# A change to a kernel

A Trainium2 kernel in raw Bass. Each change is traced through the code before it is run; then its result is given, and at the end why.

## The inputs

From the reference program:

~~~python
D_MODEL = 1024
BATCH = 1
SEQ = 256
DEPTH = 1
HEAD_DIM = 64
BLK = 128
A_GROUPS = ((128, 1), (512, 4), (2048, 16))
A_HEADS = 4
B_Q_HEADS = 8
B_KV_HEADS = 2
B_WINDOW = 128
C_HEADS = 4
N_BRANCH = 3
NUM_BUCKETS = 32
MAX_DISTANCE = max(w for w, _ in A_GROUPS)
D_FF = 4 * D_MODEL
CONV_WIDTH = 3
EPS = 1e-6
A_WIDTH = A_HEADS * HEAD_DIM
B_WIDTH = B_Q_HEADS * HEAD_DIM
C_WIDTH = C_HEADS * HEAD_DIM
B_GROUP = B_Q_HEADS // B_KV_HEADS
N_A_GROUP_HEADS = len(A_GROUPS) * A_HEADS
N_BIAS_HEADS = N_A_GROUP_HEADS + B_Q_HEADS
A_QKV_COLS = 3 * N_A_GROUP_HEADS * HEAD_DIM
B_Q_COLS = B_WIDTH
B_KV_COLS = 2 * B_KV_HEADS * HEAD_DIM
C_QKV_COLS = 3 * C_WIDTH
GATE_COLS = N_BRANCH * D_MODEL
OFF_B_Q = A_QKV_COLS
OFF_B_KV = OFF_B_Q + B_Q_COLS
OFF_C = OFF_B_KV + B_KV_COLS
OFF_GATE = OFF_C + C_QKV_COLS
IN_COLS = OFF_GATE + GATE_COLS
SCALE = HEAD_DIM ** -0.5
DEPTH_2 = 2
NA_HEADS = 8
GQA_Q_HEADS = 8
GQA_KV_HEADS = 2
GRID_W = 64
NA_WIN_ROWS = 8
NA_WIN_COLS = 16
def setup_inputs(seed=0):
    out = dict(first_inputs(seed))
    for name, value in second_inputs(seed + 1).items():
        if name != "x":
            out[name + "_2"] = value
    return out
def setup_inputs(seed=0):
    import zlib
    import numpy as np
    out = dict(_drawn_inputs(seed))
    spreads = {}
    factors = {'sinks': 4.972,
     'conv_b': 3.249,
     'norm_mix_2': 8.0,
     'gate_bias_2': 8.0,
     'qk_norm_2': 8.0,
     'na_rpb_2': 6.713,
     'swa_sink_2': 8.0,
     'norm_ffn_2': 8.0}
    for name, (base, spread) in spreads.items():
        noise = np.random.default_rng([zlib.crc32(name.encode()), seed]).standard_normal(out[name].shape)
        drawn = base * np.exp(spread * noise) if base else spread * noise
        out[name] = __import__('jax').numpy.asarray(drawn.astype(out[name].dtype))
    for name, factor in factors.items():
        out[name] = (out[name] * factor).astype(out[name].dtype)
    return out
~~~

## The kernel

This version passes the check below. Parts that the changes do not touch are left out, as marked.

~~~python
from contextlib import ExitStack, contextmanager
from itertools import product as product_of, zip_longest
import numpy as np
import concourse.bass as bass
from concourse import mybir
F32 = mybir.dt.float32
F32R = mybir.dt.float32r
BF16 = mybir.dt.bfloat16
U32 = mybir.dt.uint32
ACT = mybir.ActivationFunctionType
ALU = mybir.AluOpType
AX = mybir.AxisListType
# ... lines 13 to 62 left out
PH = 8
# ... lines 64 to 92 left out
def wait_alone(eng, sem, value, passed):
    eng.wait_ge(sem, value)
    eng.sem_inc(passed, 1)
class Chain:
    def __init__(self, eng, sem):
        self.eng, self.sem, self.base, self.n = eng, sem, 0, 0
# ... lines 99 to 103 left out
    def link(self, ins):
        self.step(ins)
        self.sync()
# ... lines 107 to 113 left out
        before = self.base + self.n
# ... lines 115 to 119 left out
def view(ap, *dims):
    return bass.AP(tensor=ap.tensor, offset=ap.offset, ap=[list(ap.ap[0])] + [list(d) for d in dims])
def build(nc, x_in, wstream, consts, bands, par1, par2, na_bias, experts, out):
    ctx = ExitStack()
    with ctx:
        def sb(name, shape, dt=F32):
            return ctx.enter_context(nc.sbuf_tensor(name, shape, dt))
        def sem(name):
            return ctx.enter_context(nc.semaphore(name))
# ... lines 129 to 136 left out
        SMALL = sb("small", [P, 512])
# ... lines 138 to 152 left out
        before = CONST[:, C_BM:C_BM + S]
# ... lines 154 to 200 left out
        negm, sums, rsum = ([SMALL[:, at + 8 * turn:at + 8 * turn + 8] for turn in range(2)] for at in (224, 240, 256))
# ... lines 202 to 211 left out
        tsq, tshare, tstd, trstd, eps_col = SMALL[:, 320:323], SMALL[:, 324:325], SMALL[:, 326:328], SMALL[:, 328:330], SMALL[:, 330:331]
        fsq, fshare, fstd, frstd = SMALL[:, 332:336], SMALL[:, 336:338], SMALL[:, 338:340], SMALL[:, 340:342]
        HB = D // 2
        def bank(b, n=1):
            return ps[:, b * 512:(b + n) * 512]
        def two(t, b):
            return t[:, 2 * b:2 * b + 2, :].rearrange("p c n -> p (c n)")
        x0_loaded, x1_loaded, ident_loaded, const_loaded, par1_loaded, bias_loaded = sem("x0_loaded"), sem("x1_loaded"), sem("ident_loaded"), sem("const_loaded"), sem("par1_loaded"), sem("bias_loaded")
        w_landed = [sem(f"w_landed{i}") for i in range(SLOTS)]
        held_landed = [sem(f"held_landed{i}") for i in PQ_HELD]
        half_done, squares1 = sem("half_done"), sem("squares1")
        w_hi, w_lo = sem("w_hi"), sem("w_lo")
        gates_on = sem("gates_on")
        heads_hi, heads_lo, mt_hi, mt_lo = sem("heads_hi"), sem("heads_lo"), sem("mt_hi"), sem("mt_lo")
        ff_prod, ff_hi = sem("ff_prod"), sem("ff_hi")
        proj_taken = sem("proj_taken")
        lproj_taken = sem("layer_proj_taken")
        merged = sem("merged")
        wo_taken = sem("wo_taken")
        br_taken = sem("branch_taken")
        zeroed = sem("zeroed")
# ... lines 233 to 241 stand in the diff
        out_stored = sem("out_stored")
        gains1_loaded, gains2_loaded, par2_loaded, na_loaded = sem("gains1_loaded"), sem("gains2_loaded"), sem("par2_loaded"), sem("na_loaded")
        qk_normed, turned_parts = sem("qk_normed"), sem("turned_parts")
        qksq_ready, qkvar_ready, qkstd_ready, qk_ready = sem("qksq_ready"), sem("qkvar_ready"), sem("qkstd_ready"), sem("qk_ready")
        sq_early, var_early = sem("squares_early"), sem("variance_early")
        sc_done, sc_ready = sem("sc_done"), sem("sc_ready")
        topd_ready, texp_ready, routed, gates_ready = sem("topd_ready"), sem("texp_ready"), sem("routed"), sem("gates_ready")
        g_landed = [sem(f"g_landed{i}") for i in range(RING)]
        slot_used = [sem(f"slot_used{i}") for i in range(RING)]
        dots_ready, gelu_ready, w_ready, diag_ready = sem("dots_ready"), sem("gelu_ready"), sem("w_ready"), sem("diag_ready")
        acc_ready = sem("acc_ready")
        first_query, first_scored, first_taken = sem("first_query"), sem("first_scored"), sem("first_taken")
        first_rows = sem("first_rows")
        x_left = sem("x_left_half")
        tile_squared, tile_share, tile_root, tile_rstd, tile_diag = sem("tile_squared"), sem("tile_left_share"), sem("tile_root"), sem("tile_rstd"), sem("tile_diag")
        tile_turned, turned_hi, turned_lo = sem("tile_turned"), sem("tile_turned_hi"), sem("tile_turned_lo")
        pool_passed, dve_passed = sem("pool_waits_passed"), sem("dve_waits_passed")
        class Norm:
            def __init__(self, name):
                self.sq = sem(name + "_squares")
                self.var = sem(name + "_var")
                self.std = sem(name + "_std")
                self.rstd = sem(name + "_rstd")
                self.hn = sem(name + "_normed")
                self.xp = sem(name + "_transposed")
                self.hi = sem(name + "_hi")
                self.hT = sem(name + "_hT")
# ... lines 269 to 293 left out
        def norm_dve_rstd(dve, nm, l, split=None):
# ... lines 295 to 304 left out
            nc.vector.reciprocal(rstd, std).then_inc(nm.rstd, 1)
# ... lines 306 to 354 left out
        def norm_dve_post(dve, ch, nm, gained, split=None):
# ... lines 356 to 383 left out
        def tile_scaled(dve, l, t):
            dve.wait_ge(tile_root, l * TT + t + 1)
            nc.vector.reciprocal(trstd[:, t:t + 1], tstd[:, t:t + 1]).then_inc(tile_rstd, 1)
# ... lines 387 to 410 left out
        def split_hi(act, n, at=0):
# ... lines 412 to 421 left out
        def split_lo(dve, n, at=0):
# ... lines 423 to 425 left out
        def split_pe(pe, n, at=0):
# ... lines 427 to 429 left out
        class At:
            def __init__(self, i, halves, held_turns=0):
                self.layer, self.halves, self.landed = i, i * halves, i * (16 * (halves // SLOTS - held_turns))
# ... lines 433 to 440 left out
        def group_fm(pe, g, b, at=0, parts=(range(KC),), also=None, done=0):
# ... lines 442 to 452 left out
        def half_fm(pe, n, b, h, at=0):
# ... lines 454 to 457 left out
        def half_tok(pe, n, b, h, at=0, also=None):
            if h == 0:
                nc.tensor.matmul(bank(b), ZERO[:, 0:P], ZERO[:, :], start=True, stop=False)
            w = split_pe(pe, n, at)
            for t in range(TT):
                for c in range(h * HC, (h + 1) * HC):
                    if also and t == 0:
                        also(c)
                    ins = product(ps[:, b * 512 + t * GC:b * 512 + (t + 1) * GC], feat(c, t * P, P), cols(w, c % HC * GC, GC),
                                  False, c == KC - 1 and t == TT - 1)
            ins.then_inc(half_done, 1)
        def group_tok(pe, g, b, at=0, also=None):
            for h in range(2):
                half_tok(pe, 2 * g + h, b, h, at, also)
        def pair_tok(pe, n, b, at, also=None):
            for i in range(4):
                w = split_pe(pe, n + i, at)
                if also:
                    also(i)
                for t in range(TT):
                    for c in (2 * i, 2 * i + 1):
# ... lines 479 to 486 stand in the diff
                self.lows = 0
                for b in batches:
                    b.turns = turns_of(b)
                    self.lows += len(b.turns) - 1
                    b.low = self.lows
        class Batch:
            def __init__(self, at, fill, rows, width, q, col, kind, bias=None, sink=None):
                self.at, self.fill, self.rows, self.width, self.q, self.col = at, fill, rows, width, q, col
                self.kind, self.bias, self.sink = kind, bias, sink
                self.n = len(rows)
                self.wide = width + (sink is not None)
                self.blocks = self.n * width // P
                self.copies = -(-self.blocks // 4)
                self.fills = self.copies + 1
                self.values = fill + self.copies
                self.turn = at % 2
                self.direct = False
                self.L = LG[self.turn][:, 0:self.n * self.wide].rearrange("p (n w) -> p n w", n=self.n)
                self.ps = ps[:, 0:self.n * width].rearrange("p (n w) -> p n w", n=self.n)
        def turns_of(b):
            places = []
            for r, (pieces, _) in enumerate(b.rows):
                at = r * b.width
# ... lines 510 to 513 left out
            for side in product_of((0, HD), repeat=4):
# ... lines 515 to 517 left out
                plans.append((sum(max(len(low), len(high)) for low, high in halves), len(halves), halves))
            best = min(plans, key=lambda plan: plan[:2])
            return [[x for pair in zip_longest(low, high) for x in pair if x] for low, high in best[2]]
        def scores_pe(pe, A, b, l=0):
            if b.at:
                pe.wait_ge(A.logits, l * A.batches + b.at)
            for turn, places in enumerate(b.turns):
                if turn:
                    ins.then_inc(A.low, 1)
                    pe.wait_ge(A.low, l * A.lows + b.low)
                for _, at, q, k in places:
                    ins = nc.tensor.matmul(ps[:, at:at + k.shape[-1]], q, k, start=True, stop=True)
            ins.then_inc(A.scores, 1)
        def transposes_pe(pe, A, fill, sources, l, fills=None):
            for f in fills or range(-(-len(sources) // 4)):
                n = fill + f
                if n >= 2:
                    pe.wait_ge(A.pTt, l * A.fills + n - 1)
                for j, src in enumerate(sources[4 * f:4 * f + 4]):
                    ins = nc.tensor.transpose(ps[:, (4 + n % 2) * 512 + j * P:(4 + n % 2) * 512 + (j + 1) * P], src, ident)
                ins.then_inc(A.pTr, 1)
        def transposed_dve(dve, A, fill, count, dst, l, fills=None):
            for f in fills or range(-(-count // 4)):
                n, m = fill + f, min(4, count - 4 * f)
                dve.wait_ge(A.pTr, l * A.fills + n + 1)
                nc.vector.tensor_copy(dst[:, 4 * f * P:(4 * f + m) * P], ps[:, (4 + n % 2) * 512:(4 + n % 2) * 512 + m * P]).then_inc(A.pTt, 1)
        def probs_pe(pe, A, b, fills, l=0):
            per = b.width // P
            far = (min(4 * fills[-1] + 4, b.blocks) - 1) // per >= b.n // 2
            pe.wait_ge(A.probs, 2 * (l * A.batches + b.at) + (2 if far else 1))
            transposes_pe(pe, A, b.fill, [b.L[:, r, k * P:(k + 1) * P] for r in range(b.n) for k in range(per)], l, fills)
        def values_pe(pe, A, b, l=0):
            per = b.width // P
            out = bank(4 + b.values % 2)
            for j in range(b.n // 2):
                pe.wait_ge(A.pTt, l * A.fills + b.fill + max(b.copies - 1, -(-(2 * j + 2) * per // 4)))
                for k in range(per):
                    for side in range(2):
                        r = 2 * j + side
                        ins = nc.tensor.matmul(out[side * HD:(side + 1) * HD, j * P:(j + 1) * P], b.rows[r][1][k], PT[:, r * per + k, :],
                                               start=k == 0, stop=k == per - 1)
            ins.then_inc(A.pTr, 1)
        def logits_dve(dve, ch, A, b, l=0):
            if b.sink is not None:
                ch.step(nc.vector.tensor_copy(b.L[:, :, b.width:], b.sink.unsqueeze(2)))
            dve.wait_ge(A.scores, l * A.batches + b.at + 1)
            src, dst, bias = b.ps, b.L[:, :, 0:b.width], b.bias
            if len(bias.shape) == 3 and bias.shape[1] != b.n:
                src = ps[:, 0:b.n * b.width].rearrange("p (n w) -> p n w", n=bias.shape[1])
                dst = LG[b.turn][:, 0:b.n * b.width].rearrange("p (n w) -> p n w", n=bias.shape[1])
            ch.link(nc.vector.scalar_tensor_tensor(out=dst, in0=src, scalar=SCALE, in1=bias,
                                                   op0=ALU.mult, op1=ALU.add))
            nc.vector.tensor_reduce(negm[b.turn][:, 0:b.n], b.L, AX.X, ALU.max, negate=True).then_inc(A.logits, 1)
        def probs_act(act, A, b, half, l=0):
            if half == 0:
                act.wait_ge(A.logits, l * A.batches + b.at + 1)
# ... lines 574 to 588 stand in the diff
            return slice(b.col // P, b.col // P + b.n // 2), slice(b.q * P, (b.q + 1) * P)
        def heads_out(b):
            return bank(4 + b.values % 2)[:, 0:b.n * HD].rearrange("p (c n) -> p c n", n=P)
        def heads_act(act, A, b, l=0):
            act.wait_ge(A.pTr, l * A.fills + b.values + 1)
            nc.scalar.activation(FH[:, *heads_of(b)], heads_out(b), ACT.Copy).then_inc(heads_hi, 1)
        def heads_dve(dve, ch, A, b, l=0):
            if b.direct:
                dve.wait_ge(heads_hi, A.hi_before + l * (A.early + 2) + A.early + b.direct)
                nc.vector.tensor_tensor(FL[:, *heads_of(b)], heads_out(b), FH[:, *heads_of(b)], ALU.subtract).then_inc(A.pTt, 1)
            else:
                dve.wait_ge(A.pTr, l * A.fills + b.values + 1)
                nc.vector.tensor_copy(OT[:, *heads_of(b)], heads_out(b)).then_inc(A.pTt, 1)
        beta, keeps = LG, HN
        def stick_act(act, A, b):
            act.wait_ge(A.scores, b.at + 1)
            n = b.n * b.width
            nc.scalar.activation(beta[b.turn][:, 0:n], ps[:, 0:n], ACT.Sigmoid, scale=SCALE)
            nc.scalar.activation(keeps[:, b.turn, 0:n], ps[:, 0:n], ACT.Sigmoid, scale=-SCALE).then_inc(A.logits, 1)
        def stick_dve(dve, ch, A, b):
            n, w = b.n * b.width, b.width
            prod = Y.rearrange("p t d -> p (t d)")[:, 8:8 + b.n * (w + 1)].rearrange("p (n w) -> p n w", n=b.n)
            zeros = Y.rearrange("p t d -> p (t d)")[:, 1100:1100 + w]
            ch.step(nc.vector.memset(prod[:, :, w:], 1.0))
            ch.step(nc.vector.memset(zeros, 0.0))
            dve.wait_ge(A.logits, b.at + 1)
            k3 = keeps[:, b.turn, 0:n].rearrange("p (n w) -> p n w", n=b.n)
            mask = not_before[:, S - w:S]
            ch.link(nc.vector.tensor_tensor(k3, k3, view(mask, [0, b.n], [1, w]), ALU.max))
            for r in range(b.n):
                ch.step(nc.vector.tensor_tensor_scan(prod[:, r, 0:w][:, ::-1], k3[:, r, ::-1], zeros, 1.0,
                                                     ALU.mult, ALU.add))
            ch.sync()
            b3 = beta[b.turn][:, 0:n].rearrange("p (n w) -> p n w", n=b.n)
            ch.link(nc.vector.tensor_tensor(b3, b3, prod[:, :, 1:], ALU.mult))
            mask = before[:, S - w:S]
            nc.vector.tensor_tensor(b3, b3, view(mask, [0, b.n], [1, w]), ALU.mult).then_inc(A.probs, 2)
        def straight(batches):
            batches[-2].direct, batches[-1].direct = 1, 2
        def heads_parts(eng, A, b, l=0):
            for f in range(A.early):
                if eng is nc.scalar:
                    eng.wait_ge(A.pTt, l * A.fills + b.fill)
                    nc.scalar.activation(two(FH, f), two(OT, f), ACT.Copy).then_inc(heads_hi, 1)
                else:
                    eng.wait_ge(heads_hi, A.hi_before + l * (A.early + 2) + f + 1)
                    nc.vector.tensor_tensor(two(FL, f), two(OT, f), two(FH, f), ALU.subtract).then_inc(heads_lo, 1)
        def early_branch_pe(pe, A, b, g0, chunks, l=0, at=0):
            pe.wait_ge(heads_lo, A.lo_before + l * A.early + -(-len(chunks) // 2))
            for h in range(2):
                first_branch(pe, 2 * g0 + h, 0, h, chunks, at)
        def first_branch(pe, n, b, h, chunks, at):
            w = split_pe(pe, n, at)
            for c in chunks:
                product(ps[:, b * 512 + h * S:b * 512 + (h + 1) * S], cols(w, c * P, P), feat(c, 0, S), c == chunks[0], c == chunks[-1])
        def branches_pe(pe, A, fill, g0, parts, l=0, at=0):
            pe.wait_ge(heads_lo, A.lo_before + (l + 1) * A.early)
            pe.wait_ge(A.pTt, l * A.fills + fill)
            for g in range(BR):
                if g >= 2:
                    pe.wait_ge(br_taken, g - 1 if isinstance(at, int) else l * BR + BR + g - 1)
                group_fm(pe, g0 + g, 3 * (g % 2), at, parts=parts, done=(2, 1, 0, 0)[g])
        def merge_act(act, A, fill, g0, l=0, at=0):
# ... lines 652 to 660 left out
        def merge_dve(dve, ch, A, fill, g0, n_br, gates, l=0, at=0):
            dve.wait_ge(*gates)
            done = 0 if isinstance(at, int) else l * BR + BR
            def merge(g):
# ... lines 665 to 677 left out
                for j in range(1, n_br):
                    ins = nc.vector.tensor_tensor(dst, dst, tmp[:, (j - 1) * 512:j * 512], ALU.add)
                    if j < n_br - 1:
                        ch.link(ins)
# ... lines 682 to 716 left out
        batches1 = []
        def add1(**kw):
            batches1.append(Batch(len(batches1), sum(b.fills for b in batches1), **kw))
        def half(tile3, c, h, sl):
            return tile3[HD * h:HD * (h + 1), c, sl]
        def rows_a(heads, q):
            rows = []
            for h in heads:
                hs = [(g * A_H + h) for g in range(A_G)]
                rows.append(([(half(aqT, j // 2, j % 2, slice(q * P, (q + 1) * P)),
                               half(akT, j // 2, j % 2, slice(0, (q + 1) * P))) for j in hs],
                             [av[:, k, j * HD:(j + 1) * HD] for j in hs for k in range(q + 1)]))
            return rows
        a_blocks = biasA.rearrange("p h g w -> p (h g) w")
        add1(rows=rows_a(range(4), 0), width=3 * P, q=0, col=0, kind="softmax", bias=a_blocks[:, :, P:S])
        for h in (0, 2):
            add1(rows=rows_a((h, h + 1), 1), width=3 * S, q=1, col=h * HD, kind="softmax",
                 bias=a_blocks[:, 3 * h:3 * h + 6, :])
        for q in range(TT):
            rows = [([(half(bqT, h % 4, h // 4, slice(q * P, (q + 1) * P)),
                       bkT[HD * (h // 4):HD * (h // 4 + 1), 0:(q + 1) * P])],
                     [bv[:, k, HD * (h // 4):HD * (h // 4 + 1)] for k in range(q + 1)]) for h in range(B_H)]
            add1(rows=rows, width=(q + 1) * P, q=q, col=A_H * HD, kind="softmax",
                 bias=biasB[:, :, (1 - q) * P:S], sink=PAR[:, P_SK:P_SK + B_H])
        for q in range(TT):
            rows = [([(half(cqT, h // 2, h % 2, slice(q * P, (q + 1) * P)),
                       half(ckT, h // 2, h % 2, slice(0, (q + 1) * P)))],
                     [cv[:, k, h * HD:(h + 1) * HD] for k in range(q + 1)]) for h in range(C_H)]
# ... lines 745 to 751 stand in the diff
            order = []
            for b in batches[1:]:
                past = batches[b.at - 1]
                order += [("N", past, 0), ("S", b)] + ([("V", batches[b.at - 2])] if b.at > 1 else []) + [("N", past, 1)] + turned(past)
            return order + [("N", batches[-1], 0)]
        def last_steps(batches):
            b, last = batches[-2:]
            c = last.copies
            middle = [("T", last, range(1, c - 1))] if c > 2 else []
            return [("N", last, 1), ("O", b), ("V", b), ("T", last, range(1)), ("P", b)] + middle + [("F", b), ("T", last, range(c - 1, c)), ("V", last)]
        order1 = ["G"] * 10 + [("S", batches1[0]), "G", "G"] + attention(batches1)
        order1 += ["G"] * (IN_QKV + IN_GATE - order1.count("G")) + last_steps(batches1)
        assert order1.count("G") == IN_QKV + IN_GATE
        QK_FILLS = (4, 3)
        qk_fill = (0, QK_FILLS[0])
        batches2 = []
        for kind in range(2):
            for q in range(TT):
                rows = []
                for h in range(NQ):
                    if kind == 0:
                        c, k, part = h // 2, 4 + h // 2, h % 2
                        vals = [va[:, t, h * HD:(h + 1) * HD] for t in range(TT)]
                    else:
                        c, k, part = 8 + h % 4, 12, h // 4
                        vals = [vb[:, t, HD * part:HD * (part + 1)] for t in range(TT)]
                    rows.append(([(half(qkT, c, part, slice(q * P, (q + 1) * P)), half(qkT, k, part, slice(0, S)))], vals))
                if kind == 0:
                    bias, sink = naB[:, :, (2 - 2 * q) * GRID_W:(2 - 2 * q) * GRID_W + S], None
                else:
                    bias = view(CONST[:, C_SW + q * S:C_SW + q * S + S], [0, NQ], [1, S])
                    sink = PAR[:, Q_SK:Q_SK + NQ]
                batches2.append(Batch(len(batches2), sum(QK_FILLS) + sum(b.fills for b in batches2), rows=rows, width=S, q=q,
                                      col=kind * NQ * HD, kind="softmax", bias=bias, sink=sink))
# ... lines 786 to 792 stand in the diff
        behind = rest2.index("G") + 1
        order2 += rest2[:behind] + [("Q", 1, range(0, 2)), ("Q", 1, range(2, 3))] + rest2[behind:] + last_steps(batches2)
        assert order2.count("G") == L_PROJ + L_GATE
        N2 = L_PROJ + L_GATE + L_PQ
        block = ctx.enter_context(nc.Block())
        @block.sync
        def _(sp):
            sp.dma_start(X[:, 0, :], x_in[0:P, :]).then_inc(x0_loaded, 16)
            sp.dma_start(CONST[:, C_ID:C_BM], consts[:, C_ID:C_BM]).then_inc(ident_loaded, 16)
            for n in range(SLOTS):
                sp.dma_start(W[:, n, :], wstream[n]).then_inc(w_landed[n], 16)
            def reload(n):
                last = n - SLOTS
                while held(last) is not None:
                    last -= SLOTS
                sp.wait_ge(w_lo, last + 1)
                sp.dma_start(W[:, n % SLOTS, :], wstream[n]).then_inc(w_landed[n % SLOTS], 16)
            whole = (L_HALF - SLOTS) // SLOTS
            with sp.Fori(0, whole) as k:
                for s in range(SLOTS):
                    sp.wait_ge(w_lo, k * SLOTS + s + 1)
                    sp.dma_start(W[:, s, :], wstream[k * SLOTS + SLOTS + s]).then_inc(w_landed[s], 16)
            for n in range(SLOTS + whole * SLOTS, HALVES):
                l, local = divmod(n - L_HALF, L_HALVES)
                if held(n) is not None:
                    continue
                if n >= L_HALF + L_HALVES and 0 < local < SLOTS:
                    sp.wait_ge(g_landed[RING - 1], l * USES * 16)
                reload(n)
                e = local - HELD_BESIDE
                if 0 <= e < len(PQ_HELD):
                    if e == 0:
                        sp.wait_ge(lpT_taken, l * L_FILLS + batches2[-1].values + 1)
                    gains_end = Q_QKN + (e - HELD_ARENA + 1) * HW - Q_GF
                    if gains_end > 0 and e >= HELD_ARENA:
                        sp.wait_ge(n_peer.hn, 4 * l + -(-min(gains_end, D) // GC))
                    sp.dma_start(held_place(e), wstream[L_HALF + l * L_HALVES + 2 * LG_PQ + PQ_HELD[e]]).then_inc(held_landed[e], 16)
            sp.wait_ge(x_ready, 3 * LAYERS + 2 * TT - 1)
            sp.wait_ge(g_landed[RING - 1], LAYERS * USES * 16)
            sp.dma_start(out[0:P, :], X[:, 0, :]).then_inc(out_stored, 16)
            sp.wait_ge(x_left, (LAYERS + 1) * TT)
            sp.dma_start(out[P:S, 0:HB], X[:, 1, 0:HB]).then_inc(out_stored, 16)
            sp.wait_ge(out_stored, 48)
        @block.gpsimd
        def _(pool):
# ... lines 838 to 843 stand in the diff
                q4 = QK[:, :, 2 * NQ * HD:].rearrange("p t (h s d) -> p t h s d", s=2, d=32)
                x1, x2 = q4[:, :, :, 0, :], q4[:, :, :, 1, :]
                cos = view(CONST[:, C_COS:C_COS + 1], [32, TT], [0, 10], [1, 32])
                sin = view(CONST[:, C_SIN:C_SIN + 1], [32, TT], [0, 10], [1, 32])
                r4 = [rots[j // 2][:, j % 2, :].rearrange("p (t h d) -> p t h d", t=TT, h=10) for j in range(4)]
                for j, (a, c) in enumerate(((x1, cos), (x2, sin), (x1, sin), (x2, cos))):
                    nc.gpsimd.tensor_tensor(r4[j], a, c, ALU.mult).then_inc(turned_parts, 1)
# ... lines 851 to 856 stand in the diff
                        wait_alone(pool, first_rows, rows, pool_passed)
                    nc.gpsimd.indirect_dma_start(
                        ring[:, r, :], None, experts,
                        bass.IndirectOffsetOnAxis(ap=EIDX[:, b, c * RING + r:c * RING + r + 1], axis=0)).then_inc(g_landed[r], 16)
                def gathers(k, b):
                    wait_alone(pool, routed, l * ROUTES + k + 1, pool_passed)
                    for c in range(PASSES):
                        for r in range(RING):
                            gather(b, c, r, l * USES + k * PASSES + c)
                for r in range(RING):
                    gather(0, 0, r, l * USES, l * 2 + r + 1 if r < 2 else None)
                wait_alone(pool, routed, l * ROUTES + 1, pool_passed)
                for r in range(RING):
                    gather(0, 1, r, l * USES + 1)
                gathers(1, 1)
                with pool.Fori(0, STEPS // 2 - 1) as i:
                    for b in range(2):
                        gathers(i * 2 + (2 + b), b)
        @block.tensor
        def _(pe):
            for r in range(RING):
# ... lines 878 to 883 left out
            for what in order1:
# ... lines 885 to 904 left out
                elif what[0] == "S":
                    b = what[1]
                    pe.wait_ge(proj_taken, 9 if b.at < 3 else 12 if b.at < 5 else 15)
                    scores_pe(pe, AT1, b)
                elif what[0] == "T":
                    probs_pe(pe, AT1, what[1], what[2])
                elif what[0] == "P":
                    pe.wait_ge(proj_taken, IN_QKV + IN_GATE)
                    early_branch_pe(pe, AT1, what[1], G_BR, PARTS1[0])
                elif what[0] == "F":
                    first_branch(pe, 2 * G_BR + 2, 3, 0, PARTS1[0], 0)
                elif what[0] == "V":
                    values_pe(pe, AT1, what[1])
            branches_pe(pe, AT1, fill_o1, G_BR, PARTS1)
# ... lines 919 to 955 left out
            for l in range(LAYERS):
# ... lines 957 to 981 left out
                for what in order2:
# ... lines 983 to 990 left out
                    elif what[0] == "Q":
# ... lines 992 to 994 left out
                        transposes_pe(pe, AT2, qk_fill[part], [QK[:, t, c * P:(c + 1) * P] for c in range(h0 // 2, h1 // 2) for t in range(TT)],
                                      l, what[2])
                    elif what[0] == "S":
                        part = what[1].at // TT
                        pe.wait_ge(lpT_taken, l * L_FILLS + qk_fill[part] + QK_FILLS[part])
                        scores_pe(pe, AT2, what[1], l)
                    elif what[0] == "T":
                        pe.wait_ge(lproj_taken, l * N2 + L_PROJ)
                        probs_pe(pe, AT2, what[1], what[2], l)
                    elif what[0] == "P":
                        pe.wait_ge(lproj_taken, l * N2 + L_PROJ + L_GATE)
                        early_branch_pe(pe, AT2, what[1], G_LAYER + LG_BR, PARTS2[0], l, at)
                    elif what[0] == "F":
                        first_branch(pe, 2 * (G_LAYER + LG_BR) + 2, 3, 0, PARTS2[0], at)
                    elif what[0] == "V":
                        values_pe(pe, AT2, what[1], l)
                branches_pe(pe, AT2, fill_o2, G_LAYER + LG_BR, PARTS2, l, at)
# ... lines 1012 to 1108 left out
        def _(act):
# ... lines 1110 to 1157 left out
            for what in order1:
                if what == "G":
                    split_hi(act, 2 * g + SLOTS)
                    if due:
                        probs_act(act, AT1, *due.pop(0))
# ... lines 1163 to 1166 left out
                elif what[0] == "S" and what[1].kind == "softmax":
                    due += [(what[1], 0), (what[1], 1)]
                elif what[0] == "S":
                    for b, half in due:
                        probs_act(act, AT1, b, half)
                    due = []
                    stick_act(act, AT1, what[1])
                elif what[0] == "O":
                    heads_parts(nc.scalar, AT1, what[1])
                elif what[0] == "F":
                    gates_act(3 * KC, (proj_taken, IN_QKV + IN_GATE))
                elif what[0] == "V" and what[1].direct:
                    heads_act(act, AT1, what[1])
            merge_act(act, AT1, fill_o1, G_BR)
# ... lines 1181 to 1239 left out
            for l in range(LAYERS):
# ... lines 1241 to 1286 left out
                for what in order2:
                    if what == "G":
                        split_hi(act, L_HALF + 2 * g + SLOTS, at)
                        if due:
                            probs_act(act, AT2, *due.pop(0), l)
# ... lines 1292 to 1302 left out
                    elif what[0] == "O":
                        heads_parts(nc.scalar, AT2, what[1], l)
                    elif what[0] == "F":
                        gates_act(2 * KC, (lproj_taken, l * N2 + L_PROJ + L_GATE))
                    elif what[0] == "V" and what[1].direct:
                        heads_act(act, AT2, what[1], l)
                merge_act(act, AT2, fill_o2, G_LAYER + LG_BR, l, at)
# ... lines 1310 to 1415 left out
        def _(dve):
# ... lines 1417 to 1425 left out
            for what in order1:
# ... lines 1427 to 1430 left out
                if what == "G":
# ... lines 1432 to 1434 left out
                    if stick:
                        stick_dve(dve, ch, AT1, stick)
                        stick = None
                elif what[0] == "T":
                    probs_dve(dve, ch, AT1, what[1], what[2])
                elif what[0] == "V":
                    heads_dve(dve, ch, AT1, what[1])
                elif what[0] == "O":
                    heads_parts(nc.vector, AT1, what[1])
                elif what[0] == "N":
                    normed_dve(dve, ch, AT1, what[1], what[2])
                elif what[0] in "PF":
                    pass
                elif what[1].kind == "softmax":
                    if what[1].at == 0:
                        dve.wait_ge(bias_loaded, BANDS_PARTS * 16)
                    logits_dve(dve, ch, AT1, what[1])
# ... lines 1452 to 1454 left out
            merge_dve(dve, ch, AT1, fill_o1, G_BR, 3, (gates_on, 1))
            dve.wait_ge(par1_loaded, 16)
            for g in range(WO):
# ... lines 1458 to 1462 left out
                ch.step(nc.vector.tensor_tensor(YG[:, :, g * GC:(g + 1) * GC], Y[:, :, g * GC:(g + 1) * GC],
                                                view(PAR[:, P_POST + g * GC:P_POST + (g + 1) * GC], [0, TT], [1, GC]), ALU.mult))
# ... lines 1465 to 1527 left out
            for t in range(TT):
# ... lines 1529 to 1535 left out
                nc.vector.reciprocal(frstd[:, t:t + 1], fstd[:, t:t + 1]).then_inc(ff_rstd, 1)
# ... lines 1537 to 1549 left out
            for l in range(LAYERS):
# ... lines 1551 to 1571 left out
                def heads_var(part):
                    dve.wait_ge(qksq_ready, l * 2 + part + 1)
                    ch.link(nc.vector.tensor_reduce(hssq[part], qksq[part].rearrange("p t (h d) -> p (t h) d", d=HD), AX.X, ALU.add))
                    nc.vector.tensor_scalar(hssq[part], hssq[part], 1.0 / HD, EPS, ALU.mult, ALU.add).then_inc(qkvar_ready, 1)
                def heads_normed(part):
# ... lines 1577 to 1579 left out
                    ch.link(nc.vector.reciprocal(hrstd[part], hrstd[part]))
                    qk = QK[:, :, h0 * HD:h1 * HD]
                    qk4 = qk.rearrange("p t (h d) -> p t h d", d=HD)
                    ch.link(nc.vector.tensor_tensor(qk4, qk4, view(hrstd[part], [n, TT], [1, n], [0, HD]), ALU.mult))
                    return nc.vector.tensor_tensor(qk, qk, view(PAR[:, Q_QKN + h0 * HD:Q_QKN + h1 * HD], [0, TT], [1, n * HD]), ALU.mult)
                g, later = 0, []
                for what in order2:
# ... lines 1587 to 1603 left out
                    elif what[0] == "S":
                        if what[1].at == 0:
                            dve.wait_ge(na_loaded, (l + 1) * len(NA_AFTER) * 16)
                        logits_dve(dve, ch, AT2, what[1], l)
                    elif what[0] == "Q":
                        h0, h1 = QK_PARTS[what[1]]
                        transposed_dve(dve, AT2, qk_fill[what[1]], h1 - h0, qkT[:, h0 // 2:h1 // 2, :].rearrange("p c n -> p (c n)"), l, what[2])
                    elif what[0] == "T":
                        probs_dve(dve, ch, AT2, what[1], what[2], l)
                    elif what[0] == "O":
                        heads_parts(nc.vector, AT2, what[1], l)
                    elif what[0] == "N":
                        normed_dve(dve, ch, AT2, what[1], what[2], l)
                    elif what[0] == "V":
                        heads_dve(dve, ch, AT2, what[1], l)
                merge_dve(dve, ch, AT2, fill_o2, G_LAYER + LG_BR, 2, (gates_on, l + 2), l, at)
# ... lines 1620 to 1623 left out
                for g in range(WO):
# ... lines 1625 to 1639 left out
                    nc.vector.tensor_tensor(HN[:, :, g * GC:(g + 1) * GC], dst,
                                            view(PAR[:, Q_GF + g * GC:Q_GF + (g + 1) * GC], [0, TT], [1, GC]), ALU.mult).then_inc(n_peer.hn, 1)
# ... lines 1642 to 1644 left out
                def keyed(rc, k):
                    if isinstance(k, int):
                        at = PH + k % 3 if k < PH else k - PH
                        scores = SC[:, at:at + 1, :, :]
                    else:
                        scores = SC[:, bass.ds(k - PH, 1), :, :]
                    def ranked(j):
                        vals, best, where = scores[:, 0, j, :] if isinstance(k, int) else keys[:, j, :], sv[:, j, :], si[:, j, :]
                        def first():
                            if j == 0 and not isinstance(k, int):
                                rc.link(nc.vector.tensor_copy(keys, scores.rearrange("p a s n -> p (a s) n")))
                            rc.link(nc.vector.max(best[:, 0:8], vals))
                            rc.link(nc.vector.max_index(where[:, 0:8], best[:, 0:8], vals))
                        def second():
                            rc.link(nc.vector.match_replace(vals, best[:, 0:8], vals, LOWEST))
                            rc.link(nc.vector.max(best[:, 8:16], vals))
# ... lines 1661 to 1663 left out
                def paired(rc, k, b, t, gates_free=None):
                    def sums():
                        rc.sync()
                        rc.step(nc.vector.tensor_copy(siF, si))
                        rc.link(nc.vector.tensor_tensor(cand.rearrange("p (a b) -> p a b", a=TOPK), view(sv[:, 0, :], [1, TOPK], [0, TOPK]),
                                                        view(sv[:, 1, :], [0, TOPK], [1, TOPK]), ALU.add))
                        rc.link(nc.vector.max(topv[:, 0:8], cand))
                    def first():
                        rc.link(nc.vector.max_index(sel[:, 0, 0:8], topv[:, 0:8], cand))
                        rc.link(nc.vector.match_replace(cand, topv[:, 0:8], cand, LOWEST))
                    def second():
                        rc.link(nc.vector.max(topv[:, 8:16], cand))
                        rc.step(nc.vector.max_index(sel[:, 0, 8:16], topv[:, 8:16], cand))
                    both = tuple((j, eq, eq.rearrange("p (k a) -> p k a", a=TOPK)) for j, eq in enumerate((eqA, eqB)))
                    def split():
# ... lines 1679 to 1681 left out
                        rc.link(nc.vector.tensor_scalar(sel[:, 2, :], sel[:, 0, :], TOPK - 1, None, ALU.bitwise_and))
                        rc.link(nc.vector.tensor_copy(abF, sel[:, 1:3, :]))
                    def matched():
                        for j, eq, eq3 in both:
                            rc.step(nc.vector.tensor_tensor(eq3, view(abF[:, j, :], [1, TOPK], [0, TOPK]), view(iota16, [0, TOPK], [1, TOPK]), ALU.is_equal))
                    def taken():
                        rc.sync()
                        for j, eq, eq3 in both:
                            rc.step(nc.vector.tensor_tensor(eq3, eq3, view(siF[:, j, :], [0, TOPK], [1, TOPK]), ALU.mult))
                    def rows():
# ... lines 1692 to 1695 left out
                        rc.link(nc.vector.scalar_tensor_tensor(out=eF[:, 0, :], in0=eF[:, 0, :], scalar=float(NKEY), in1=eF[:, 1, :],
                                                               op0=ALU.mult, op1=ALU.add))
                        nc.vector.tensor_scalar(EIDX[:, b, :], eF[:, 0, :], lbase, None, ALU.add).then_inc(routed, 1)
                    def gates():
# ... lines 1700 to 1702 left out
                        rc.link(nc.vector.reciprocal(ersum, esum))
                        nc.vector.tensor_scalar(GWT[:, b, :], topv, ersum, None, ALU.mult).then_inc(gates_ready, 1)
                    return sums, first, second, split, matched, taken, rows, gates
# ... lines 1706 to 1711 left out
                def first_key(j):
                    vals = bank(4 + j)[:, 0:NKEY]
                    rc.link(nc.vector.max(sv[:, j, 0:HALF], vals))
                    rc.link(nc.vector.max_index(si[:, j, 0:HALF], sv[:, j, 0:HALF], vals))
                def second_key(j):
# ... lines 1717 to 1719 left out
                    rc.link(nc.vector.max(sv[:, j, HALF:TOPK], rest))
                    rc.step(nc.vector.max_index(si[:, j, HALF:TOPK], sv[:, j, HALF:TOPK], rest))
                def halves_as_rows(at):
                    return (lambda: rc.step(nc.vector.tensor_copy(siF[:, 0, at:at + HALF], si[:, 0, at:at + HALF])),
                            lambda: rc.link(nc.vector.tensor_scalar(siF[:, 1, at:at + HALF], si[:, 1, at:at + HALF], float(l * EXPERTS), None, ALU.add)))
                def pick_rows(at, keys_n, shift, out0, free=None):
                    n, wide = HALF, HALF * keys_n
                    rc.step(nc.vector.tensor_scalar(sel[:, 1, 0:n], sel[:, 0, at:at + n], shift, None, ALU.logical_shift_right))
                    rc.link(nc.vector.tensor_scalar(sel[:, 2, 0:n], sel[:, 0, at:at + n], keys_n - 1, None, ALU.bitwise_and))
                    rc.link(nc.vector.tensor_copy(abF[:, :, 0:n], sel[:, 1:3, 0:n]))
                    eqs = [(j, eq[:, 0:wide].rearrange("p (k a) -> p k a", a=keys_n)) for j, eq in enumerate((eqA, eqB))]
                    for j, eq3 in eqs:
                        rc.step(nc.vector.tensor_tensor(eq3, view(abF[:, j, :], [1, n], [0, keys_n]), view(iota16, [0, n], [1, keys_n]), ALU.is_equal))
                    rc.sync()
                    for j, eq3 in eqs:
                        rc.step(nc.vector.tensor_tensor(eq3, eq3, view(siF[:, j, :], [0, n], [1, keys_n]), ALU.mult))
# ... lines 1736 to 1752 left out
                rc.link(nc.vector.tensor_tensor(cand[:, 0:HALF * HALF].rearrange("p (a b) -> p a b", a=HALF), view(sv[:, 0, :], [1, HALF], [0, HALF]),
                                                view(sv[:, 1, :], [0, HALF], [1, HALF]), ALU.add))
                rc.link(nc.vector.max(topv[:, 0:HALF], cand[:, 0:HALF * HALF]))
                rc.link(nc.vector.max_index(sel[:, 0, 0:HALF], topv[:, 0:HALF], cand[:, 0:HALF * HALF]))
# ... lines 1757 to 1764 left out
                nc.vector.reciprocal(rstd, std).then_inc(n_peer.rstd, 1)
# ... lines 1766 to 1769 left out
                rc.link(nc.vector.tensor_tensor(cand.rearrange("p (a b) -> p a b", a=TOPK), view(sv[:, 0, :], [1, TOPK], [0, TOPK]),
                                                view(sv[:, 1, :], [0, TOPK], [1, TOPK]), ALU.add))
                rc.link(nc.vector.match_replace(cand, topv[:, 0:HALF], cand, LOWEST))
                lo_query(5)
                rc.link(nc.vector.max(topv[:, HALF:TOPK], cand))
                rc.link(nc.vector.max_index(sel[:, 0, HALF:TOPK], topv[:, HALF:TOPK], cand))
# ... lines 1776 to 1783 left out
                rc.link(nc.vector.reciprocal(ersum, esum))
# ... lines 1785 to 1942 left out
def kernel(**inputs):
# ... lines 1944 to 1948 left out
    for name, a in laid.items():
        arrays["in_" + name] = np.ascontiguousarray(a, dtype=np.float32)
        args.append(nc.dram_tensor("in_" + name, a.shape, F32, kind="ExternalInput").ap())
    result = nc.dram_tensor("result", (S, D), F32, kind="ExternalOutput").ap()
    build(nc, *args, result)
    return run(nc, [arrays], core_ids=[0]).results[0]["result"].reshape(1, S, D)
~~~

## The check

Each version is built for the chip and then run in the instruction-level simulator with its race detector on. The run must end, and the outputs must be finite and agree with the reference within bounds. A version can fail by a data race, a semaphore race, a deadlock, NaN or inf, wrong values, a read of memory that it has not written, or a refusal by the build. The simulator fills memory that was never written with NaN and refuses most reads of bytes that still belong to an earlier tile.

## Change 1, to the kernel above

~~~diff
--- before.py
+++ after.py
@@ -233,9 +233,10 @@
         dve_step, route_step = sem("dve_step"), sem("route_step")
         x_ready = sem("x_ready")
         low_scores, llow_scores = sem("low_scores"), sem("layer_low_scores")
+        inverse_ready = sem("inverse_ready")
         scores_ready, logits_ready, exps_ready, probs_ready = sem("scores_ready"), sem("logits_ready"), sem("exps_ready"), sem("probs_ready")
         pT_ready, pT_taken = sem("pT_ready"), sem("pT_taken")
-        lscores_ready, llogits_ready, lexps_ready, lprobs_ready = sem("layer_scores_ready"), sem("layer_logits_ready"), sem("layer_exps_ready"), sem("layer_probs_ready")
+        lscores_ready, llogits_ready, lprobs_ready = sem("layer_scores_ready"), sem("layer_logits_ready"), sem("layer_probs_ready")
         lpT_ready, lpT_taken = sem("layer_pT_ready"), sem("layer_pT_taken")
         ff_tile, ff_squared, ff_share, ff_root, ff_rstd = sem("ff_tile"), sem("ff_squared"), sem("ff_left_share"), sem("ff_root"), sem("ff_rstd")
         ff_init, ff_conv, ff_gelu, ff_gated = sem("ff_init"), sem("ff_conv"), sem("ff_gelu"), sem("ff_gated")
@@ -479,8 +480,8 @@
                         ins = product(bank(b + t), feat(c, t * P, P), cols(w, c % 2 * 2 * GC, 2 * GC), c == 0, c == KC - 1)
                 ins.then_inc(half_done, 1)
         class Attn:
-            def __init__(self, low, scores, logits, exps, probs, pTr, pTt, batches, fills, early, hi_before, lo_before):
-                self.low, self.scores, self.logits, self.exps, self.probs = low, scores, logits, exps, probs
+            def __init__(self, low, scores, logits, soft_before, probs, pTr, pTt, batches, fills, early, hi_before, lo_before):
+                self.low, self.scores, self.logits, self.soft_before, self.probs = low, scores, logits, soft_before, probs
                 self.early, self.hi_before, self.lo_before = early, hi_before, lo_before
                 self.pTr, self.pTt = pTr, pTt
                 self.batches, self.fills = len(batches), fills
@@ -574,15 +575,21 @@
             for r in range(half * b.n // 2, (half + 1) * b.n // 2):
                 ins = nc.scalar.activation(b.L[:, r, :], b.L[:, r, :], ACT.Exp, bias=negm[b.turn][:, r:r + 1],
                                            accum_out=sums[b.turn][:, r:r + 1])
-            ins.then_inc(A.exps, 1)
+            ins.then_inc(exps_ready, 1)
         def normed_dve(dve, ch, A, b, half, l=0):
             if b.kind != "softmax":
                 return
             r0, r1 = half * b.n // 2, (half + 1) * b.n // 2
-            dve.wait_ge(A.exps, 2 * (l * A.batches + b.at) + half + 1)
-            ch.link(nc.vector.reciprocal(rsum[b.turn][:, r0:r1], sums[b.turn][:, r0:r1]))
-            part = b.L[:, r0:r1, 0:b.width]
-            nc.vector.tensor_tensor(part, part, view(rsum[b.turn][:, r0:r1], [1, r1 - r0], [0, b.width]), ALU.mult).then_inc(A.probs, 1)
+            dve.wait_ge(exps_ready, A.soft_before + 2 * (l * A.batches + b.at) + half + 1)
+            nc.vector.reciprocal(rsum[b.turn][:, r0:r1], sums[b.turn][:, r0:r1]).then_inc(inverse_ready, 1)
+        def normed_pool(pool, A, b, l=0):
+            if b.kind != "softmax":
+                return
+            for half in range(2):
+                r0, r1 = half * b.n // 2, (half + 1) * b.n // 2
+                part = b.L[:, r0:r1, 0:b.width]
+                wait_alone(pool, inverse_ready, A.soft_before + 2 * (l * A.batches + b.at) + half + 1, pool_passed)
+                nc.gpsimd.tensor_tensor(part, part, view(rsum[b.turn][:, r0:r1], [1, r1 - r0], [0, b.width]), ALU.mult).then_inc(A.probs, 1)
         def probs_dve(dve, ch, A, b, fills, l=0):
             transposed_dve(dve, A, b.fill, b.blocks, PT.rearrange("p k n -> p (k n)"), l, fills)
         def heads_of(b):
@@ -745,7 +752,7 @@
             add1(rows=rows, width=(q + 1) * P, q=q, col=(A_H + B_H) * HD, kind="stick")
         fill_o1 = sum(b.fills for b in batches1)
         straight(batches1)
-        AT1 = Attn(low_scores, scores_ready, logits_ready, exps_ready, probs_ready, pT_ready, pT_taken, batches1, 0, 3, 0, 0)
+        AT1 = Attn(low_scores, scores_ready, logits_ready, 0, probs_ready, pT_ready, pT_taken, batches1, 0, 3, 0, 0)
         def turned(b):
             return ["G", ("T", b, range(0, min(2, b.copies)))] + (["G", ("T", b, range(2, b.copies))] if b.copies > 2 else ["G"])
         def attention(batches):
@@ -786,7 +793,8 @@
         fill_o2 = sum(QK_FILLS) + sum(b.fills for b in batches2)
         straight(batches2)
         L_FILLS = fill_o2
-        AT2 = Attn(llow_scores, lscores_ready, llogits_ready, lexps_ready, lprobs_ready, lpT_ready, lpT_taken, batches2, L_FILLS, 2, 5, 3)
+        SOFT1 = 2 * sum(b.kind == "softmax" for b in batches1)
+        AT2 = Attn(llow_scores, lscores_ready, llogits_ready, SOFT1, lprobs_ready, lpT_ready, lpT_taken, batches2, L_FILLS, 2, 5, 3)
         order2 = ["G"] * (L_PROJ - 2) + [("Q", 0, range(0, 2)), "G", ("Q", 0, range(2, 4)), "G",
                                          ("S", batches2[0]), "G", "G"]
         rest2 = attention(batches2)
@@ -838,6 +846,8 @@
             nc.gpsimd.memset(ZERO[:, :], 0.0)
             nc.gpsimd.memset(eps_col, EPS)
             nc.gpsimd.memset(lbase, 0.0).then_inc(zeroed, 1)
+            for b in batches1:
+                normed_pool(pool, AT1, b)
             pool.wait_ge(const_loaded, 16)
             for l in range(LAYERS):
                 wait_alone(pool, qk_normed, l + 1, pool_passed)
@@ -851,6 +861,8 @@
                 wait_alone(pool, turned_parts, l * 4 + 4, pool_passed)
                 nc.gpsimd.tensor_tensor(x1, r4[0], r4[1], ALU.subtract).then_inc(qk_ready, 1)
                 nc.gpsimd.tensor_tensor(x2, r4[2], r4[3], ALU.add).then_inc(qk_ready, 1)
+                for b in batches2:
+                    normed_pool(pool, AT2, b, l)
                 def gather(b, c, r, use, rows=None):
                     wait_alone(pool, slot_used[r], use + 1, pool_passed)
                     if rows:
~~~

### Trace

1. Diff, in order:
   - Semaphores: `inverse_ready` is added and `lexps_ready` removed.
   - `Attn`: the `exps` argument becomes the number `soft_before`.
   - `probs_act`: now increments the global `exps_ready`.
   - `normed_dve`: keeps only the reciprocal, outside the chain, and increments `inverse_ready`.
   - `normed_pool`: new; it multiplies `b.L` by `rsum` and increments `A.probs`.
   - `AT1` and `AT2`: get 0 and `SOFT1`.
   - Pool stream: runs `normed_pool` over `batches1` after its memsets, and over `batches2` after the rotations and before the gathers.

2. Are the batch numbers right? `batches1` holds A at 0, 1, 2, B at 3, 4 and stick at 5, 6. `SOFT1` = 2*5 = 10. ScalarE makes two increments per softmax batch: batch 0 gives 1, 2; batch 2 gives 5, 6; batch 4 gives 9, 10. In the first layer, batch 0 half 0 waits for 10 + 0 + 0 + 1 = 11, the next increment. `batches2` has four entries, so layer l starts at 10 + 8l. The last is batch 3 half 1 at 10 + 8l + 8. The stick batches come last and leave no gap, so the arithmetic holds. `Attn` has one argument swapped for another in the same position in both calls.

3. Are the new Pool operands legal? `b.L` is a view of `LG`, which `LG[self.turn]` indexes and which the exp ACTIVATE reads and writes. `rsum` lies in `SMALL`, an `sbuf_tensor`. `sb` defaults to F32. PSUM is not touched. The multiply is elementwise and each Q7 core stays on its own partitions. Legal.

4. Does Pool read `rsum` before it is written? The reciprocal carries `.then_inc(inverse_ready, 1)`, and Pool waits for the exact count. DVE waited on `exps_ready`, incremented by the last exp of the half; ScalarE is strict FIFO, so the half's earlier exps are covered. The value chain exp, reciprocal, multiply is closed. Dropping `ch.link` loses only the wait between the two former DVE instructions.

5. Can a slot of `LG` or `rsum` be reused while Pool is at work? Batch 2 shares turn 0 with batch 0. DVE order is N(0,1), G, T(0) and so on, then N(1,0), S(2). T(0) waits on `pTr`, which PE increments after `probs_pe` has waited on `A.probs`. If that wait means what it says, Pool has finished batch 0 before S(2) writes `LG[0]`, and before the reciprocal of batch 2 writes `rsum[0]`. This closure depends on each probs count naming one increment, so those counts need tracing.

6. Who increments `probs_ready` now? Pool, through `normed_pool`: `.then_inc(A.probs, 1)`, ten times, for batches 0 to 4. Also DVE, in `stick_dve`, whose last line ends `.then_inc(A.probs, 2)`, for batches 5 and 6. Before the change both came from DVE, one queue in program order with its chain waits. Now two engines feed one counter.

7. Order around the change of kind, from `attention` with b = batch 5 and past = batch 4: N(4,0), S(5), V(3), N(4,1), G, T(4, 0..1), G, T(4, 2..3). Batch 4 has 8 rows of 256, 16 blocks and 4 copies, so it does have the two T steps. On DVE, S(5) issues no logits; its branch lies in the omitted lines, but `if stick: stick_dve(...)` sits under "G". The first G after S(5) precedes T(4). DVE therefore issues the reciprocal of (4,1), then at that G the G work and `stick_dve` for batch 5, and only afterwards the copies of T(4).

8. Does anything make the batch 5 increment wait for Pool's multiply of batch 4? `stick_dve` waits `A.logits` >= 6. ScalarE gives that after `A.scores` >= 6 in `stick_act`. PE gives that score at S(5), which waits `logits` >= 5 and `proj_taken`, and which precedes T(4) in its order. None of these waits on `probs_ready` for batch 4. V(3) needs batch 3's transposes, hence Pool counts up to 8 only. Pool's counts 9 and 10 stay unordered with DVE's +2.

9. The waits that meet this, by number. PE at T(4, 0..1): `far = (min(8,16)-1)//2 = 3 >= 4` is false, so the wait is 2*4+1 = 9. At T(4, 2..3), 15//2 = 7 >= 4 gives 10. With Pool at 8, the stick +2 alone makes 10 and satisfies both. With Pool at 9, it makes 11 and satisfies 10 with half 1 still being multiplied. PE could then transpose `b.L` rows while Pool writes them.

10. Would timing hide it? Half 1 is 4*256 = 1024 elements; at the roughly 2.6 cycles per element that the Trainium skill, "GPSIMD Engine Reference", gives for two-input work, that is about 2.2 µs after the reciprocal. The stick work has memsets, a max, four scans and two products, so Pool may often finish first. That is only relative speed: two engines run unsynchronised except through semaphores, as the skill's architecture page states. The increments remain unordered with the wait.

11. Could the omitted DVE lines at G close it? Printed lines show no wait on a Pool multiply there, and G's PE and ScalarE counterparts come before T(4). Nothing printed supplies the order.

12. Second attention: `lprobs_ready` receives increments from Pool alone, in batch order. Batch 3's waits are 2*(4l+3)+1 and +2, the exact Pool counts. Clean.

13. Deadlock? Pool reaches `batches1` before `qk_normed`, and batches 0 to 4 depend only on ScalarE and DVE. In a layer, `qk_normed` and the rotations precede the softmax, and the gathers follow. The printed waits form no cycle.

14. Ranking: the mixed increments on `probs_ready` are present on every schedule as an unordered pair with waits 9 and 10. A resulting data race on `LG[0]` or wrong values needs the early schedule. The forecast is a semaphore race at the last softmax batch before stick.

Verdict before the run: it fails with a semaphore race (chance of passing: 7 in 100).

### Result

The version failed with a semaphore race.

~~~text
SemaphoreRace: DVE (I-12509) increments semaphore 144:probs_ready from 10 to 12 and is not ordered after PE (I-2493)'s wait for it >= 9, which can be met by Pool (I-387) (incremented it to 9) and also by this update: on hardware the wait may pass after either.
~~~

## Trying a fix

Steps 8 and 9 found it: DVE I-12509 is the batch 5 `.then_inc(A.probs, 2)` from 10 to 12, PE I-2493 is the T(4, 0..1) wait for 9, and Pool I-387 is batch 4's first half. DVE must increment only after Pool's ten counts.

~~~diff
--- before.py
+++ after.py
@@ -630,4 +630,5 @@
             ch.link(nc.vector.tensor_tensor(b3, b3, prod[:, :, 1:], ALU.mult))
             mask = before[:, S - w:S]
+            dve.wait_ge(A.probs, 2 * b.at)
             nc.vector.tensor_tensor(b3, b3, view(mask, [0, b.n], [1, w]), ALU.mult).then_inc(A.probs, 2)
         def straight(batches):
~~~

Batch 5 now waits for 10, all from Pool, so its increment comes after those that PE's waits for 9 and 10 count. Batch 6 waits for 12, which batch 5 supplies. No cycle appears: N(4,1), which feeds Pool's tenth multiply, precedes `stick_dve` on DVE. The remaining risks are an unprinted use of `LG` or `SMALL` and a fault in the second attention hidden by this stop. Chance of passing: 85 in 100.

The patched version passed the check.

The run confirms that the added wait removes the reported race and that the stream ends without deadlock; the patched version was not run on a chip. The patch cures the fault and keeps Pool's multiplies. It gives up one overlap: DVE's last stick product of batch 5, and the DVE work queued behind it, can no longer run beside Pool's multiplies of batch 4. That `stick_dve` comes after N(4,1) on DVE rests partly on left-out lines that set `stick`; the run without a deadlock agrees with it. For batch 6 the wait for 12 is supplied by DVE's own earlier update.

## Why change 1 failed

This is the rule behind the message: for a wait for at least a count, an increment that it did not count but that can also meet it must be ordered after the wait or after the increments that it counted. Before the change `normed_dve` and `stick_dve` both incremented from DVE, in program order and with chained waits.

A chip could be harmed: the Trainium skill's architecture page says engines synchronise only through semaphores, so PE could transpose `b.L` before or during Pool's multiply. That early schedule was not run.

The trace in hindsight. The forecast was right. Step 6 found the two producers, step 8 the missing order, and step 9 the wait that the message names. Step 10's guess that Pool "may often finish first" fits the reported order. Steps 7 and 11 rested partly on the omitted DVE lines that set `stick` and do the G work; the message settles that they do not order the update. Step 13 was wrong that batches 0 to 4 depend only on ScalarE and DVE: `logits_dve` waits for PE's scores, and PE's transposes of each batch wait for Pool's own multiplies. The failing run leaves the deadlock question of step 13 open, but the patched version keeps the same Pool stream and ended. Overlapping access to `LG[0]` was not run.

To carry over. When part of a counter's increments moves to another engine, list every remaining producer of that semaphore and check, for each wait, that every increment it does not count but that can also meet it is ordered after that wait or after the increments that it counts.
